# A change to a kernel

A Trainium2 kernel in raw Bass. Each change is traced through the code before it is run; then its result is given, and at the end why.

## The inputs

From the reference program:

~~~python
D_MODEL = 1024
BATCH = 1
SEQ = 512
DEPTH = 2
DEC_BATCH = 8
DEC_SEQ = 8
PAST_LEN = 4096
PAGE_SIZE = 128
HEAD_DIM = 64
HG_HEADS = 4
HG_DK = 64
HG_DV = 64
ATT_HEADS = 6
GLA_HEADS = 6
GLA_DK = 32
GLA_DV = 64
GLA_GATE_RANK = 16
GLA_TAU = 16.0
MIX_WIDTH = HG_HEADS * HG_DV + ATT_HEADS * HEAD_DIM + GLA_HEADS * GLA_DV
D_FF = 4 * D_MODEL
D_PLE = 256
ROPE_THETA = 500000.0
ROT_FRACTION = 4
DILATED_PATTERNS = ((128, 1), (512, 4), (2048, 16))
MAX_WINDOW = 2048
QUERY_BLOCK = 128
RECUR_CHUNK = 64
EPS = 1e-6
IN_SPLITS = (HG_HEADS * HG_DK, HG_HEADS * HG_DK, HG_HEADS * HG_DV, HG_HEADS * HG_DV,
             ATT_HEADS * HEAD_DIM, ATT_HEADS * HEAD_DIM, ATT_HEADS * HEAD_DIM,
             GLA_HEADS * GLA_DK, GLA_HEADS * GLA_DK, GLA_HEADS * GLA_DV, GLA_GATE_RANK, GLA_HEADS * GLA_DV)
D_IN = sum(IN_SPLITS)
kernel_name = 'hybrid_hgrn2_dilated_gla_decode_step'
_drawn_inputs = setup_inputs
def setup_inputs(seed: int = 0) -> dict:
    key = jax.random.key(seed)
    ks = jax.random.split(key, 24)
    f32 = jnp.float32
    win = min(MAX_WINDOW, PAST_LEN)
    def nrm(k, shape, scale):
        return jax.random.normal(k, shape, f32) * scale
    def gain(k, n):
        return 1.0 + 0.1 * jax.random.normal(k, (DEPTH, n), f32)
    return {
        'x_prompt': nrm(ks[0], (BATCH, SEQ, D_MODEL), 1.0),
        'x_sample': nrm(ks[1], (DEC_BATCH, DEC_SEQ, D_MODEL), 1.0),
        'state_hgrn': nrm(ks[2], (DEPTH, DEC_BATCH, HG_HEADS, HG_DK, HG_DV), 0.5),
        'state_gla': nrm(ks[3], (DEPTH, DEC_BATCH, GLA_HEADS, GLA_DK, GLA_DV), 0.5),
        'cache_k': nrm(ks[4], (DEPTH, DEC_BATCH, win, ATT_HEADS, HEAD_DIM), 1.0),
        'cache_v': nrm(ks[5], (DEPTH, DEC_BATCH, win, ATT_HEADS, HEAD_DIM), 1.0),
        'p_prompt': nrm(ks[6], (DEPTH, BATCH, SEQ, D_PLE), 1.0),
        'p_sample': nrm(ks[7], (DEPTH, DEC_BATCH, DEC_SEQ, D_PLE), 1.0),
        'norm_pre_mix': gain(ks[8], D_MODEL),
        'w_in': nrm(ks[9], (DEPTH, D_MODEL, D_IN), D_MODEL ** -0.5),
        'hgrn_lb': nrm(ks[10], (DEPTH, HG_HEADS * HG_DK), 0.5),
        'hgrn_norm': gain(ks[11], HG_HEADS * HG_DV),
        'attn_norm': gain(ks[12], ATT_HEADS * HEAD_DIM),
        'gla_w_gate2': nrm(ks[13], (DEPTH, GLA_GATE_RANK, GLA_HEADS * GLA_DK), GLA_GATE_RANK ** -0.5),
        'gla_b_gate': nrm(ks[14], (DEPTH, GLA_HEADS * GLA_DK), 0.1),
        'gla_norm': gain(ks[15], GLA_HEADS * GLA_DV),
        'w_out': nrm(ks[16], (DEPTH, MIX_WIDTH, D_MODEL), MIX_WIDTH ** -0.5),
        'norm_post_mix': gain(ks[17], D_MODEL),
        'norm_pre_mlp': gain(ks[18], D_MODEL),
        'w_up': nrm(ks[19], (DEPTH, D_MODEL, D_FF), D_MODEL ** -0.5),
        'w_down': nrm(ks[20], (DEPTH, D_FF, D_MODEL), D_FF ** -0.5),
        'norm_post_mlp': gain(ks[21], D_MODEL),
        'w_ple_gate': nrm(ks[22], (DEPTH, D_MODEL, D_MODEL), D_MODEL ** -0.5),
        'w_ple': nrm(ks[23], (DEPTH, D_PLE, D_MODEL), D_PLE ** -0.5),
    }
def setup_inputs(seed=0):
    import zlib
    import numpy as np
    out = dict(_drawn_inputs(seed))
    spreads = {}
    factors = {}
    for name, (base, spread) in spreads.items():
        noise = np.random.default_rng([zlib.crc32(name.encode()), seed]).standard_normal(out[name].shape)
        drawn = base * np.exp(spread * noise) if base else spread * noise
        out[name] = __import__('jax').numpy.asarray(drawn.astype(out[name].dtype))
    for name, factor in factors.items():
        out[name] = (out[name] * factor).astype(out[name].dtype)
    return out
~~~

## The kernel

This version passes the check below. Parts that the changes do not touch are left out, as marked.

~~~python
import math
from contextlib import ExitStack
import numpy as np
import concourse.bass as bass
from concourse import mybir
from concourse.alu_op_type import AluOpType as ALU
F32 = mybir.dt.float32
F32R = mybir.dt.float32r
U32 = mybir.dt.uint32
ACT = mybir.ActivationFunctionType
AX_X = mybir.AxisListType.X
P = 128
# ... lines 13 to 15 left out
T = SEQ + NEW
HALF = T // 2
# ... lines 18 to 86 left out
C_IDENT, C_ONES, C_HEADSUM, C_ROT = 0, P, 2 * P, 3 * P
# ... lines 88 to 96 left out
C_EPS = C_SCALE + 1
# ... lines 98 to 157 left out
        self.eng, self.sem, self.up, self.n = eng, sem, up, at(sem, 0)[1]
# ... lines 159 to 166 left out
def build(nc, x_t, consts, params, w_first, p_t, s0_in, w_units, ck, cv,
          y_out, kp_out, kn_out, vp_out, vn_out, ck_out, cv_out, sp_out, ss_out):
    with ExitStack() as ctx:
        def sb(name, cols):
            return ctx.enter_context(nc.sbuf_tensor(name, [P, cols], F32))
# ... lines 172 to 189 left out
        X = x_sb[:, :].rearrange("p (k t) -> p k t", k=KT)
        PT_IN = pt_sb[:, :].rearrange("p (k t) -> p k t", k=2)
        EBL = ebl_sb[:, :].rearrange("p (r c) -> p r c", r=4)
        IDENT, ONES = con[:, C_IDENT:C_IDENT + P], con[:, C_ONES:C_ONES + P]
        HEADSUM, ROT = con[:, C_HEADSUM:C_HEADSUM + P], con[:, C_ROT:C_ROT + P]
        COS, SIN, RESET = con[:, C_COS:C_COS + T], con[:, C_SIN:C_SIN + T], con[:, C_RESET:C_RESET + T]
        EPS_C = con[:, C_EPS:C_EPS + 1]
# ... lines 197 to 199 left out
        pair = [ctx.enter_context(nc.psum_tensor(f"pair{i}", [P, 2, 512], F32)) for i in range(4)]
        bank = [pair[i // 2][:, i % 2] for i in range(8)]
        def home(name):
            return pair[2 if name in APART else Q[name] % 2]
# ... lines 204 to 240 left out
        so_mm_h, so_read, rso_ready, pv_mm, pv_ev = (sem(n) for n in ("so_mm_h", "so_read", "rso_ready", "pv_mm", "pv_ev"))
# ... lines 242 to 249 left out
        total_of, before = {}, {}
        def up(s, n):
            total_of[s.num] = total_of.get(s.num, 0) + n
            return s, n
        def at(s, n):
            return s, before.get(s.num, 0) + n
# ... lines 256 to 320 left out
        for layer in range(DEPTH):
# ... lines 322 to 382 left out
            SQO = [X[:, 2 + i] for i in range(3)] + [PT_IN[:, i] for i in range(2)]
# ... lines 384 to 522 left out
            def _(pe):
                def claim(name):
# ... lines 525 to 527 left out
                    return pair[q % 2]
# ... lines 529 to 534 left out
                for half in range(2):
                    mm = nc.tensor.matmul(ps[:, half, 0:HALF], ONES, SUM_PRE[:, half * HALF:(half + 1) * HALF],
                                          start=True, stop=True)
                mm.then_inc(*up(lin_mm, 1))
                def steps(ps, wh, wl, k):
                    cols = slice(k * P, (k + 1) * P)
                    for half in range(2):
                        out, t = ps[:, half, 0:HALF], slice(half * HALF, (half + 1) * HALF)
# ... lines 543 to 558 left out
                for i, name in enumerate(IN1):
# ... lines 560 to 567 left out
                    if name == "hq0":
                        pe.wait_ge(*at(s_par0, 0))
                        pe.wait_ge(*at(lin_ev, Q["gq1"] + 1))
                        for z in range(2):
                            ps = claim(f"z{z}")
                            for half in range(2):
                                mm = nc.tensor.matmul(ps[:, half, 0:HALF], par[64:80, W_G2 + P * z:W_G2 + P * (z + 1)],
                                                      Q4[64:80, 3, half * HALF:(half + 1) * HALF], start=True, stop=True)
                            mm.then_inc(*up(lin_mm, 1))
                for g in range(2):
                    ps = claim(f"vs{g}")
                    for j in range(4):
                        i = R_V + 4 * g + j
                        pe.wait_ge(*at(w_split, i + 1))
                        for tt in (TT, 0, 1, 2, 3):
                            if g > 0 and j == 0 and tt < TT:
                                pe.wait_ge(*at(v_ev, tt + 1))
                            out = ps[:, 0, :] if tt == TT else bank[4 + tt]
# ... lines 586 to 595 left out
                def project(n, lo=0, hi=6 * KT):
# ... lines 597 to 601 left out
                    for m in range(lo, hi):
                        half, k, part = m // (3 * KT), m // 3 % KT, m % 3
                        out, t, cols = home(name)[:, half, 0:HALF], slice(half * HALF, (half + 1) * HALF), slice(k * P, (k + 1) * P)
# ... lines 605 to 612 left out
                def total(name, lhsT, tiles, ready):
                    ps = claim(name)
                    pe.wait_ge(*at(*ready))
                    for half in range(2):
                        for i, t in enumerate(tiles):
                            mm = nc.tensor.matmul(ps[:, half, 0:HALF], lhsT, t[:, half * HALF:(half + 1) * HALF],
                                                  start=i == 0, stop=i == len(tiles) - 1)
                    mm.then_inc(*up(lin_mm, 1))
                def turn_kd(tt):
# ... lines 622 to 624 left out
                    for r in range(4):
                        mm = nc.tensor.transpose(bank[4 + tt % 2][0:m, r * P:(r + 1) * P],
                                                 LV[0][:, r, tt * P:tt * P + m], IDENT)
                    mm.then_inc(*up(kdt_mm, 1))
                def chunks(tt):
# ... lines 630 to 633 left out
                    for h in range(HEADS + 2):
                        r, row, n = HEAD_AT[h] if h < HEADS else (3, 64 + 32 * (h - HEADS), 32)
                        for c in (2 * tt, 2 * tt + 1):
                            rows = slice(64 * (c % 2), 64 * (c % 2) + 64)
                            mm = nc.tensor.matmul(bank[4 + c % 4][row:row + n, r * 64:(r + 1) * 64],
# ... lines 639 to 643 left out
                def inter(i):
                    heads, b_ = (2 * i, 2 * i + 1), bank[4 + i % 2]
# ... lines 646 to 664 left out
                def sample_states(r):
# ... lines 666 to 669 left out
                    for h in range(HEADS):
                        if HEAD_AT[h][0] == r:
                            _, row, n = HEAD_AT[h]
                            pe.wait_ge(*at(vx_ready, h + 1))
                            nc.tensor.matmul(bank[6 + r % 2][row:row + n, :], KDT[0:NEW, TT, r * P + row:r * P + row + n],
# ... lines 675 to 707 left out
                def partners(i):
# ... lines 709 to 713 left out
                    for half in range(2):
                        mm = nc.tensor.matmul(pair[3][:, half, 0:HALF], ROT, ROTQK[:, i, half * HALF:(half + 1) * HALF],
                                              start=True, stop=True)
                    mm.then_inc(*up(rot_mm, 1))
                gi = si = 0
                for l in range(len(LEVELS)):
                    if l == 0:
                        pe.wait_ge(*at(in_ev, HEADS // 2))
                        pe.wait_ge(*at(us_ev, 4))
                        kq = (K4, Q4)
                    else:
                        pe.wait_ge(*at(lv_ready, l))
                        kq = (LV[l % 2], LV[l % 2])
                    for first in range(0, len(GROUPS), 2):
                        if l >= 4 and first >= 2:
                            partners(2 * (l - 4) + first // 4)
                        if first >= 2 and l < len(LEVELS) - 1:
                            project(5 + l, *((0, 18) if first == 2 else (18, 33)))
                        if gi >= 2:
                            pe.wait_ge(*at(lv_ev, gi))
                        couple, n_heads = GROUPS[first:first + 2], len(GROUPS[first])
                        for i in range(n_heads):
                            for c2 in range(TT):
                                for g, heads in enumerate(couple):
                                    r, row, n = HEAD_AT[heads[i]]
                                    w = taken(l)
                                    for o in (0, 64):
                                        t = slice((2 * c2 * CH) + o, (2 * c2 + 1) * CH + o)
                                        out = bank[4 + g][o:o + 64, (4 * i + c2) * w:(4 * i + c2 + 1) * w]
                                        mm = nc.tensor.matmul(split(out, l), kq[0][row:row + n, r, t],
                                                              late(kq[1][row:row + n, r, t], l), start=True, stop=True)
                                    if i == n_heads - 1 and c2 == TT - 1:
                                        mm.then_inc(*up(lv_mm, 1))
                        gi += 2
                        if l in SMALL:
                            if si >= 2:
                                pe.wait_ge(*at(ls_ev, si))
                            for i in range(n_heads):
                                for g, heads in enumerate(couple):
                                    r, row, n = HEAD_AT[heads[i]]
                                    w = taken(l)
                                    mm = nc.tensor.matmul(split(bank[6 + g][0:NEW, i * w:(i + 1) * w], l), kq[0][row:row + n, r, SEQ:T],
                                                          late(kq[1][row:row + n, r, SEQ:T], l), start=True, stop=True)
                                    if i == n_heads - 1:
                                        mm.then_inc(*up(ls_mm, 1))
                            si += 2
                    if l < len(LEVELS) - 1:
                        project(5 + l, 33)
                for t in range(5):
                    ev, od = bank[4 + 2 * (t % 2)], bank[5 + 2 * (t % 2)]
                    if t == 0:
                        pe.wait_ge(*at(lv_ev, gi))
                        pe.wait_ge(*at(ls_ev, si))
                        pe.wait_ge(*at(rot_ev, 6))
                    if t >= 2:
                        pe.wait_ge(*at(o_ready, t - 1))
                    for h in (2 * t, 2 * t + 1):
                        o = 64 * (h % 2)
                        nc.tensor.matmul(ev[o:o + 64, TT * CH:(TT + 1) * CH],
                                         V[0:NEW, TT, v_cols(h):v_cols(h) + 64], ATS[0:NEW, SLOT[h], :],
                                         start=True, stop=True)
                    for c in range(TT):
                        for par_, b_ in ((0, ev), (1, od)):
                            rows = slice(64 * par_, 64 * par_ + 64)
                            for h in (2 * t, 2 * t + 1):
                                o = 64 * (h % 2)
                                mm = nc.tensor.matmul(b_[o:o + 64, c * CH:(c + 1) * CH],
                                                      V[rows, c, v_cols(h):v_cols(h) + 64], AT[rows, SLOT[h], c, :],
                                                      start=True, stop=True)
                    mm.then_inc(*up(ia_mm, 1))
                def sum_o(i):
                    pe.wait_ge(*at(sqo, i + 1))
                    if i == 0:
                        pe.wait_ge(*at(o_ready, 4))
# ... lines 788 to 794 stand in the diff
                    c, qt = COUPLES[u]
                    if u == 0:
                        pe.wait_ge(*at(o_ready, 5))
                    else:
                        pe.wait_ge(*at(ps_max, 2 * u))
                    for hp in range(2):
                        rows = slice(64 * hp, 64 * hp + 64)
                        nc.tensor.matmul(bank[4 + hp][:, 0:(qt + 1) * P], ROTQK[rows, c, qt * P:(qt + 1) * P],
# ... lines 803 to 811 stand in the diff
                    mm.then_inc(*up(pt_mm, 1))
# ... lines 813 to 818 stand in the diff
                        for hp in range(2):
                            h, o = 2 * c + hp, 64 * hp
                            mm = nc.tensor.matmul(bank[7][o:o + 64, qt * P:(qt + 1) * P],
                                                  V[:, kt, 640 + 64 * h:704 + 64 * h], PTP[hp][:, kt * P:(kt + 1) * P],
                                                  start=kt == 0, stop=kt == qt)
                    if qt == 0:
                        mm.then_inc(*up(pv_mm, 1))
                def s_scores(r, j):
                    if r == 0 and j == 0:
                        pe.wait_ge(*at(qb_ready, 12))
                        pe.wait_ge(*at(rot_ready, 6))
                        pe.wait_ge(*at(rot_ev, 6))
                    elif j == 0:
                        pe.wait_ge(*at(sp_ev, r))
                        if r >= 2:
                            pe.wait_ge(*at(so_ev, r - 1))
                    if j == 0:
                        for i in range(2):
                            for t in range(ACROSS):
                                p, c = combination(r, t)
                                nc.tensor.matmul(bank[2][32 * t:32 * t + 32, 256:256 + NEW], QB[:, 2 * p + i, c, :],
                                                 ROTQK[:, 3 + c, SEQ:T], start=i == 0, stop=i == 1)
                    first = (2 * r + j) * ACROSS
                    for t in range(ACROSS):
                        pe.wait_ge(*at(k_landed[(first + t) % KBUF], 16 * ((first + t) // KBUF + 1)))
                    for n, (lo, w) in enumerate(((0, 512), (512, 512), (1024, 256))):
                        for t in range(ACROSS):
                            b, c = piece(first + t)
                            mm = nc.tensor.matmul(bank[n][32 * t:32 * t + 32, 0:w], QB[:, b, c, :],
                                                  KB[(first + t) % KBUF][:, lo:lo + w], start=j == 0, stop=j == 1)
                    mm.then_inc(*up(ss_mm, 1))
                def s_turn(r):
                    pe.wait_ge(*at(ss_exp, r + 1))
                    if r >= 1:
                        pe.wait_ge(*at(os_ev, r))
                    for k in range(KC):
                        b_, o = (bank[2 + k // 4], P * (k % 4)) if k < 8 else (bank[0], P * (k - 8))
                        nc.tensor.transpose(b_[:, o:o + P], SMS[:, k * P:(k + 1) * P], IDENT)
                    nc.tensor.transpose(bank[0][0:NEW, 2 * P:3 * P], SMS[:, KEYS:COLS], IDENT).then_inc(*up(sp_mm, 1))
# ... lines 858 to 863 stand in the diff
                    for k in range(KC):
                        for t in range(ACROSS):
                            nc.tensor.matmul(bank[3][32 * t:32 * t + 32, P * j:P * j + P], PTB[:, k, 32 * t:32 * t + 32],
                                             VB[v_slot(first + t)][:, k, :], start=k == 0, stop=False)
                    for t in range(ACROSS):
                        c = combination(r, t)[1]
                        mm = nc.tensor.matmul(bank[3][32 * t:32 * t + 32, P * j:P * j + P],
                                              PTB[0:NEW, KC, 32 * t:32 * t + 32],
                                              V[0:NEW, TT, 640 + P * c:640 + P * c + P], start=False, stop=True)
                    mm.then_inc(*up(so_mm, 1))
                def s_back(r):
                    pe.wait_ge(*at(os_ev, r + 1))
                    if r + 1 < ROUNDS:
                        pe.wait_ge(*at(ss_max, r + 2))
                    for j in range(2):
                        mm = nc.tensor.transpose(bank[1][:, P * j:P * j + P], OS[r % 2][:, P * j:P * j + P], IDENT)
                    mm.then_inc(*up(st_mm, 1))
                sum_o(0)
                s_scores(0, 0)
                sum_o(1)
                s_scores(0, 1)
# ... lines 885 to 891 stand in the diff
                        weigh(u - 1)
# ... lines 893 to 898 stand in the diff
                            s_back(p - 1)
                        s_turn(p)
                    elif slot == 1:
                        s_weigh(p, 0)
                    elif slot == 2:
                        if p + 1 < ROUNDS:
                            s_scores(p + 1, 0)
                            s_scores(p + 1, 1)
                    else:
                        s_weigh(p, 1)
                weigh(len(COUPLES) - 1)
                s_back(ROUNDS - 1)
                def out_steps(u, n):
                    name, k = f"out{u}", XORDER[n]
                    wh, wl = w_ahead(wah_sb, u), w_ahead(wal_sb, u)
                    cols = slice(k * P, (k + 1) * P)
                    for half in range(2):
                        out, t = home(name)[:, half, 0:HALF], slice(half * HALF, (half + 1) * HALF)
                        nc.tensor.matmul(out, wh[:, cols], OH[:, XPLACE[k], t], start=n == 0, stop=False)
                        nc.tensor.matmul(out, wh[:, cols], OL[:, XLPLACE[k], t], start=False, stop=False)
                        nc.tensor.matmul(out, wl[:, cols], OH[:, XPLACE[k], t], start=False, stop=False)
                claim("out0")
                pe.wait_ge(*at(os_ev, ROUNDS))
                pe.wait_ge(*at(w_split, I_OUT + AHEAD))
                pe.wait_ge(*at(x_split, KT + EARLY))
                out_steps(0, 0)
                out_steps(0, 1)
                total("sum_att", ONES, [SQA[:, i] for i in range(3)], (sqa, 4))
                pe.wait_ge(*at(ps_max, NU))
                for n in range(2, EARLY):
                    out_steps(0, n)
                for n in range(EARLY):
                    out_steps(1, n)
            @block.scalar
            def _(act):
                st = Steps(act, act_steps, up, at)
                A = nc.scalar.activation
                def two(ap):
                    return ap.rearrange("p (a t) -> p a t", a=2)
                def evac(name, dst, func=ACT.Copy, **kw):
                    act.wait_ge(*at(lin_mm, Q[name] + 1))
                    A(two(dst), home(name)[:, :, 0:HALF], func, **kw).then_inc(*up(lin_ev, 1))
                def leading(dst, src, done):
                    return A(dst, src, ACT.Copy).then_inc(*up(done, 1))
                def split_w(i):
                    if i < RAW:
                        act.wait_ge(*at(s_w0[i], 0))
                    else:
                        act.wait_ge(*at(w_landed[slot_of(i)], 16 * loads(i)))
                    if w_former(i) is not None:
                        act.wait_ge(*at(*used_up(w_former(i))))
                    leading(w_hi_part(i), raw(i), w_hi)
                nc.scalar.preload_act_table_set("natural_log_exp_and_others")
                if layer == 0:
                    act.wait_ge(s_con, 32)
                else:
                    act.wait_ge(*at(lin_mm, 0))
                split_w(0)
                act.wait_ge(*at(lin_mm, Q["sum_pre"] + 1))
                A(two(RS), pair[Q["sum_pre"] % 2][:, :, 0:HALF], ACT.Ln, scale=1.0 / D_MODEL, bias=EPS_C).then_inc(*up(lin_ev, 1))
                act.wait_ge(*at(lin_ev, Q["sum_pre"] + 1))
                A(RS, RS, ACT.Exp, scale=-0.5).then_inc(*up(rs_ready, 1))
                for k in range(KT):
                    act.wait_ge(*at(xn_ready, k + 1))
                    leading(XH[:, k], XN[:, k], x_hi)
                    if k in (0, 2):
                        split_w(1 + k // 2)
                act.wait_ge(*at(lb_exp, 1))
                A(LBT[:, 2:6], LBT[:, 2:6], ACT.Exp).then_inc(*up(lb_exp, 1))
                evac("hf0", proj["hf0"])
# ... lines 969 to 973 left out
                evac("gq1", proj["gq1"], scale=con[:, C_SCALE:C_SCALE + 1])
# ... lines 975 to 978 left out
                evac("z0", LV[1][:, 0], ACT.Identity, bias=par[:, W_B:W_B + 1])
                evac("z1", LV[1][:, 1], ACT.Identity, bias=par[:, W_B + 1:W_B + 2])
# ... lines 981 to 985 left out
                st.step(A(LV[1][:, 2:4], LV[1][:, 2:4], ACT.Exp, scale=-1.0))
                A(LV[1][:, 2:4], LV[1][:, 2:4], ACT.Ln, bias=1.0).then_inc(*up(z_log, 1))
                act.wait_ge(*at(f_ready, 1))
                A(LV[0][:, 0:2], LV[0][:, 0:2], ACT.Ln).then_inc(*up(g_ready, 1))
                evac("gq0", proj["gq0"], scale=32.0 ** -0.5)
# ... lines 991 to 1002 left out
                for g in range(2):
                    act.wait_ge(*at(v_used, 4 * (g + 1)))
                    A(V[0:NEW, TT, 512 * g:512 * g + 512], pair[Q[f"vs{g}"] % 2][P - NEW:P, 0, :], ACT.Copy).then_inc(*up(lin_ev, 1))
                    for tt in range(TT):
                        A(V[:, tt, 512 * g:512 * g + 512], bank[4 + tt], ACT.Copy).then_inc(*up(v_ev, 1))
                        if g == 0 and tt in (1, 3):
                            split_w(14 + tt // 2)
                    if g == 0:
                        split_w(16)
                st = Steps(act, act_steps_m, up, at)
                def rstd(name, dst, scale):
                    act.wait_ge(*at(lin_mm, Q[name] + 1))
                    A(two(dst), pair[Q[name] % 2][:, :, 0:HALF], ACT.Ln, scale=scale, bias=EPS_C).then_inc(*up(lin_ev, 1))
                    act.wait_ge(*at(lin_ev, Q[name] + 1))
                    A(dst, dst, ACT.Exp, scale=-0.5).then_inc(*up(rs_ready, 1))
                def kd_turned(tt):
                    m = P if tt < TT else NEW
                    act.wait_ge(*at(kdt_mm, tt + 1))
                    A(KDT[0:m, tt], bank[4 + tt % 2][0:m, :], ACT.Copy).then_inc(*up(kdt_ev, 1))
                def carried(i):
                    act.wait_ge(*at(in_mm, i + 1))
                    A(OI[:, i, CH:SEQ], bank[4 + i % 2][:, CH:SEQ], ACT.Copy)
                    A(OI[:, i, SEQ:T], bank[4 + i % 2][:, 0:NEW], ACT.Copy).then_inc(*up(in_ev, 1))
                def decays(l):
                    act.wait_ge(*at(lv_diff, l))
                    v = LV[l % 2] if l in SMALL else LV[l % 2][:, :, 0:SEQ]
                    A(v, v, ACT.Exp).then_inc(*up(lv_exp, 1))
                split_w(17)
                evac(IN2[0], proj[IN2[0]])
                kd_turned(0)
                kd_turned(1)
                split_w(18)
                kd_turned(2)
                kd_turned(3)
                evac(IN2[1], proj[IN2[1]])
                kd_turned(4)
                split_w(19)
                evac(IN2[2], proj[IN2[2]])
                split_w(20)
                carried(0)
                carried(1)
                evac(IN2[3], proj[IN2[3]])
                split_w(21)
                for i in range(2, HEADS // 2):
                    carried(i)
                evac(IN2[4], proj[IN2[4]])
                split_w(22)
                decays(1)
                act.wait_ge(*at(st_out, 32))
                act.wait_ge(*at(lin_ev, Q[IN2[4]] + 1))
                A(GATES[:, 0:2], PT_IN, ACT.Sigmoid).then_inc(*up(gate_sig, 1))
                A(GATES[:, 2:5], LV[0][:, 0:3], ACT.Sigmoid).then_inc(*up(gate_sig, 1))
                nc.scalar.preload_act_table_set("natural_log_exp_and_others")
                def partner(i):
                    act.wait_ge(*at(rot_mm, i + 1))
                    if i < 2:
                        act.wait_ge(*at(gate_ready, 1))
                    else:
                        act.wait_ge(*at(rot_ready, i - 1))
                    A(two(ROTMP[i % 2]), pair[3][:, :, 0:HALF], ACT.Copy).then_inc(*up(rot_ev, 1))
                for l in range(len(LEVELS)):
                    if 1 <= l < len(LEVELS) - 1:
                        decays(l + 1)
                    if l >= 4:
                        partner(2 * l - 8)
                        partner(2 * l - 7)
                    if l < len(LEVELS) - 1:
                        evac(IN2[5 + l], proj[IN2[5 + l]])
                    if R_IN2 + 7 + l < R_OUT:
                        split_w(R_IN2 + 7 + l)
                xo = [0, 1, 5, 6, 7]
                act.wait_ge(*at(lin_mm, Q[IN2[-1]] + 1))
                for i in range(5):
                    act.wait_ge(*at(o_ready, i + 1))
# ... lines 1077 to 1083 stand in the diff
                    A(sm, sm, ACT.Exp, scale=-1.0, bias=NMAX[:, i % 4:i % 4 + 1],
                      accum_out=SUM[:, i % 4:i % 4 + 1]).then_inc(*up(ps_exp, 1))
                def p_turned(i):
                    act.wait_ge(*at(pt_mm, i + 1))
                    A(PTP[i % 2][:, 0:width(i)], bank[6][:, 0:width(i)], ACT.Copy).then_inc(*up(pt_ev, 1))
                def p_out(c):
                    act.wait_ge(*at(pv_mm, c + 1))
                    act.wait_ge(*at(gate_ready, 6))
                    A(SQA[:, c, 0:SEQ], bank[7][:, :], ACT.Square).then_inc(*up(sqa, 1))
                    A(X[:, 2 + c, 0:SEQ], bank[7][:, :], ACT.Copy).then_inc(*up(pv_ev, 1))
                def s_exp(p):
                    act.wait_ge(*at(ss_max, p + 1))
                    A(SMS, SMS, ACT.Exp, scale=-1.0, bias=NMAXS[:, 2:3], accum_out=SUMS).then_inc(*up(ss_exp, 1))
                def s_turned(p):
                    act.wait_ge(*at(sp_mm, p + 1))
                    A(PTB[:, 0:8].rearrange("p (a k) m -> p a (k m)", a=2), pair[1][:, :, :], ACT.Copy)
                    A(PTB[:, 8:KC].rearrange("p k m -> p (k m)"), bank[0][:, 0:2 * P], ACT.Copy)
                    A(PTB[0:NEW, KC], bank[0][0:NEW, 2 * P:3 * P], ACT.Copy).then_inc(*up(sp_ev, 1))
                def s_outputs(p):
                    act.wait_ge(*at(so_mm, 2 * p + 2))
                    act.wait_ge(*at(ss_p, p + 1))
                    A(OS[p % 2], bank[3][:, 0:256], ACT.Copy, scale=RECS[:, p % 2:p % 2 + 1]).then_inc(*up(os_ev, 1))
                for i in range(3):
                    ln_o(i)
# ... lines 1108 to 1118 stand in the diff
                    p_turned(2 * u + 1)
                    if u + 1 < len(COUPLES):
                        p_exp(2 * u + 2)
                        p_exp(2 * u + 3)
                    if slot == 0:
                        s_turned(p)
                    if u == 0:
                        act.wait_ge(*at(so_read, 5))
                    for i in range(2 * u, min(2 * u + 2, 5)):
                        A(SQO[i], SQO[i], ACT.Exp, scale=-0.5).then_inc(*up(rso_ready, 1))
                    if slot == 3 and p + 1 < ROUNDS:
                        s_exp(p + 1)
                    if u == 8:
                        act.wait_ge(*at(ss_mm, 2 * ROUNDS))
                        act.wait_ge(*at(gate_ready, 7))
                    if 8 <= u < 11:
                        for k in XORDER[2 * (u - 8):min(2 * (u - 7), EARLY)]:
                            leading(OH[:, XPLACE[k]], X[:, k], x_hi)
                    if 9 <= u < 9 + AHEAD:
                        r = R_OUT + u - 9
                        act.wait_ge(*at(w_landed[slot_of(r)], 16 * loads(r)))
                        leading(w_ahead(wah_sb, u - 9), raw(r), w_hi)
                s_outputs(ROUNDS - 1)
                p_out(2)
                act.wait_ge(*at(so_ev, ROUNDS))
                A(SQA[:, :, SEQ:T], X[:, 2:5, SEQ:T], ACT.Square).then_inc(*up(sqa, 1))
                rstd("sum_att", RSA, 1.0 / 384)
                for n, k in enumerate(XORDER[EARLY:]):
                    act.wait_ge(*at(att_ready, n + 1))
                    leading(OH[:, XPLACE[k]], X[:, k], x_hi)
            @block.vector
            def _(dve):
                st = Steps(dve, dve_steps, up, at)
                tt_, ts_, stt = nc.vector.tensor_tensor, nc.vector.tensor_scalar, nc.vector.scalar_tensor_tensor
                def remainder(dst, src, hi, done):
                    return tt_(dst, src, hi.bitcast(F32), ALU.subtract).then_inc(*up(done, 1))
                def split_w(i):
                    dve.wait_ge(*at(w_hi, i + 1))
                    remainder(w_lo_part(i), raw(i), w_hi_part(i), w_split)
                dve.wait_ge(*at(s_par0, 0))
                st.step(tt_(LBT[:, 0:2], par[:, W_LB:W_LB + 2], par[:, W_LB + 2:W_LB + 4], ALU.max))
                st.mark(tt_(LBT[:, 2:4], par[:, W_LB:W_LB + 2], LBT[:, 0:2], ALU.subtract))
                tt_(LBT[:, 4:6], par[:, W_LB + 2:W_LB + 4], LBT[:, 0:2], ALU.subtract).then_inc(*up(lb_exp, 1))
                st.after(st.n)
                split_w(0)
                dve.wait_ge(*at(rs_ready, 1))
                for k in range(KT + 1):
                    if k < KT:
                        stt(XN[:, k], H[:, k], par[:, W_PRE + k:W_PRE + k + 1], RS, ALU.mult, ALU.mult).then_inc(*up(xn_ready, 1))
                    if k >= 1:
                        dve.wait_ge(*at(x_hi, k))
                        if k == 1:
                            dve.wait_ge(*at(h_saved, 0))
                        remainder(XL[:, k - 1], XN[:, k - 1], XH[:, k - 1], x_split)
                        if k in (1, 3):
                            split_w(1 + k // 2)
                dve.wait_ge(*at(lb_exp, 2))
                st.step(tt_(LBT[:, 6:8], LBT[:, 2:4], LBT[:, 4:6], ALU.add))
                st.step(nc.vector.reciprocal(LBT[:, 6:8], LBT[:, 6:8]))
                st.step(tt_(LBT[:, 6:8], LBT[:, 6:8], LBT[:, 4:6], ALU.mult))
                st.step(ts_(LB, LBT[:, 6:8], par[:, W_FLAG:W_FLAG + 1], None, ALU.mult))
                st.step(ts_(OMLB, LB, -1.0, 1.0, ALU.mult, ALU.add))
                split_w(3)
                dve.wait_ge(*at(hf_sig, 1))
                f = LV[0][:, 0:2]
                for i in range(2):
                    n = st.mark(ts_(f[:, i], f[:, i], OMLB[:, i:i + 1], LB[:, i:i + 1], ALU.mult, ALU.add))
                st.after(n)
                ts_(K4[:, 0:2], f, -1.0, 1.0, ALU.mult, ALU.add).then_inc(*up(f_ready, 1))
# ... lines 1188 to 1217 left out
                for c in range(NC):
                    add = bank[4 + c % 4][:, 0:256].rearrange("p (r v) -> p r v", r=4)
# ... lines 1220 to 1230 left out
                for r in range(4):
# ... lines 1232 to 1236 left out
                    tt_(s, s, bank[6 + r % 2][0:n, :].rearrange("p (b v) -> p b v", v=64), ALU.add).then_inc(*up(us_ev, 1))
# ... lines 1238 to 1245 left out
                def scale(l):
# ... lines 1247 to 1268 left out
                def pick(l):
                    nonlocal gi, si
                    mask = con[:, C_MASK + CH * l:C_MASK + CH * (l + 1)].bitcast(U32)
                    for g, heads in enumerate(GROUPS):
                        n, s = len(heads), FIRST_SLOT[g]
                        dve.wait_ge(*at(lv_mm, gi + 1))
                        pick_from(l, AT[:, s:s + n].rearrange("p s c t -> p (s c t)"), mask, 4 * n,
                                  bank[4 + gi % 2][:, 0:4 * n * taken(l)]).then_inc(*up(lv_ev, 1))
# ... lines 1277 to 1279 left out
                        if l in SMALL:
                            dve.wait_ge(*at(ls_mm, si + 1))
                            pick_from(l, ATS[0:NEW, s:s + n].rearrange("p s t -> p (s t)"), mask[0:NEW], n,
                                      bank[6 + si % 2][0:NEW, 0:n * taken(l)]).then_inc(*up(ls_ev, 1))
# ... lines 1284 to 1289 left out
                for l in range(1, len(LEVELS)):
                    pick(l - 1)
                    scale(l)
# ... lines 1293 to 1303 left out
                for t in range(5):
                    dve.wait_ge(*at(ia_mm, t + 1))
                    x = X[:, xo[t]]
                    for par_ in range(2):
                        o3 = x[:, 0:SEQ].rearrange("p (c a s) -> p a c s", a=2, s=CH)[:, par_]
                        i3 = OI[:, t, 0:SEQ].rearrange("p (c a s) -> p a c s", a=2, s=CH)[:, par_]
                        n = st.mark(tt_(o3, i3, bank[4 + 2 * (t % 2) + par_][:, 0:4 * CH].rearrange("p (c s) -> p c s", s=CH), ALU.add))
                    tt_(x[:, SEQ:T], OI[:, t, SEQ:T], bank[4 + 2 * (t % 2)][:, 4 * CH:5 * CH], ALU.add).then_inc(*up(o_ready, 1))
                def o_norm(i):
                    x = X[:, xo[i]]
                    dve.wait_ge(*at(rso_ready, i + 1))
                    st.step(stt(x, x, par[:, W_O + xo[i]:W_O + xo[i] + 1], SQO[i], ALU.mult, ALU.mult))
                    tt_(x, x, GATES[:, i], ALU.mult).then_inc(*up(gate_ready, 1))
                def low(out, scored, bias, before, least):
                    return nc.vector.tensor_tensor_reduce(out=out, in0=scored, in1=bias, scale=-0.125, scalar=before,
                                                          op0=ALU.add, op1=ALU.min, accum_out=least)
                def p_max(i):
# ... lines 1321 to 1324 left out
                    low(SMP[i % 4][:, 0:width(i)], bank[4 + i % 2][:, 0:width(i)],
# ... lines 1326 to 1331 left out
                def s_max(p):
# ... lines 1333 to 1335 left out
                    st.step(low(SMS[:, 0:1024], pair[0][:, :, :].rearrange("p a t -> p (a t)"),
                                con[:, C_SBIAS:C_SBIAS + 1024], -NEG * 100, NMAXS[:, 0:1]))
                    st.step(low(SMS[:, 1024:KEYS], bank[2][:, 0:256],
                                con[:, C_SBIAS + 1024:C_SBIAS + KEYS], NMAXS[:, 0:1], NMAXS[:, 1:2]))
                    low(SMS[:, KEYS:COLS], bank[2][:, 256:256 + NEW],
# ... lines 1341 to 1347 left out
                def s_out(r):
                    dve.wait_ge(*at(st_mm, r + 1))
                    turned = bank[1][:, 0:2 * (P + 16)].rearrange("p (j s) -> p j s", j=2)
# ... lines 1351 to 1449 left out
            def _(pe):
                def split_product(ps, i, xh, xl, done, ready=None, order=range(KT)):
                    pe.wait_ge(*at(w_split, i + 1))
                    wh, wl = w_part(wh_sb, i), w_part(wl_sb, i)
                    for n, k in enumerate(order):
# ... lines 1455 to 1457 left out
                        for half in range(2):
                            out, t = ps[:, half, 0:HALF], slice(half * HALF, (half + 1) * HALF)
# ... lines 1460 to 1463 left out
                def claim(name):
                    q = Q[name]
                    pe.wait_ge(*at(lin_ev, q - 1))
                    return pair[q % 2]
                def claim_side(name):
# ... lines 1469 to 1471 left out
                    return pair[2 + q % 2]
                def together(units, ready, then=None):
                    for s in range(KT + BEHIND[-1]):
# ... lines 1475 to 1478 left out
                        for (name, i), lag in zip(units, BEHIND):
# ... lines 1480 to 1485 left out
                            for half in range(2):
                                out, t = home(name)[:, half, 0:HALF], slice(half * HALF, (half + 1) * HALF)
# ... lines 1488 to 1492 left out
                def total(name, ready):
                    ps = pair[3] if name == "sum_mlp" else claim(name)
                    pe.wait_ge(*at(acc_ready, ready))
                    for half in range(2):
                        mm = nc.tensor.matmul(ps[:, half, 0:HALF], ONES, ACC[:, half * HALF:(half + 1) * HALF],
                                              start=True, stop=True)
                    mm.then_inc(*up(mlp_mm if name == "sum_mlp" else lin_mm, 1))
                for u in range(AHEAD):
                    wh, wl = w_ahead(wah_sb, u), w_ahead(wal_sb, u)
                    for n in range(EARLY, KT):
# ... lines 1503 to 1505 left out
                        for half in range(2):
                            out, t = home(f"out{u}")[:, half, 0:HALF], slice(half * HALF, (half + 1) * HALF)
# ... lines 1508 to 1511 left out
                for j in range(AHEAD, KT):
# ... lines 1513 to 1515 left out
                    for n, k in enumerate(XORDER):
                        cols = slice(k * P, (k + 1) * P)
                        for half in range(2):
                            out, t = ps[:, half, 0:HALF], slice(half * HALF, (half + 1) * HALF)
# ... lines 1520 to 1523 left out
                def ple(n):
# ... lines 1525 to 1528 left out
                    for half in range(2):
                        for k in range(2):
                            o = (2 * (n % 4) + k) * P
                            mm = nc.tensor.matmul(ps[:, half, 0:HALF], raw(r)[:, o:o + P],
                                                  PT_IN[:, k, half * HALF:(half + 1) * HALF], start=k == 0, stop=k == 1)
# ... lines 1534 to 1553 left out
                def half_product(ps, i, half, ks, xh, xl):
                    wh, wl, t = w_part(wh_sb, i), w_part(wl_sb, i), slice(half * HALF, (half + 1) * HALF)
                    out = ps[:, half, 0:HALF]
# ... lines 1557 to 1563 left out
                for j, name in enumerate(lasts):
# ... lines 1565 to 1569 left out
                    half_product(pair[2 + D[name] % 2], I_GATE - LAST + j, 0, range(KT), UH, UL).then_inc(*up(half_mm, 1))
                for j, name in enumerate(lasts):
                    if j == 2:
                        claim_side(name)
                    ps, i = pair[2 + D[name] % 2], I_GATE - LAST + j
                    if j == 0:
# ... lines 1576 to 1578 left out
                        nc.tensor.matmul(sums[:, 0, 0:HALF], ONES, ACC[:, 0:HALF], start=True, stop=True).then_inc(*up(half_sum, 1))
# ... lines 1580 to 1583 left out
                for half in range(2):
# ... lines 1585 to 1587 left out
                    for s in range(KT + BEHIND[-1]):
                        if half == 0 and s == 5:
                            pe.wait_ge(*at(acc_down, KT - 1 + LAST))
                            nc.tensor.matmul(sums[:, 1, 0:HALF], ONES, ACC[:, HALF:T], start=True, stop=True).then_inc(*up(lin_mm, 1))
# ... lines 1592 to 1603 left out
            def _(act):
                A = nc.scalar.activation
                def two(ap):
                    return ap.rearrange("p (a t) -> p a t", a=2)
# ... lines 1608 to 1618 left out
                def rstd(name):
                    act.wait_ge(*at(lin_mm, Q[name] + 1))
                    A(two(RS), pair[Q[name] % 2][:, :, 0:HALF], ACT.Ln, scale=1.0 / D_MODEL, bias=EPS_C).then_inc(*up(lin_ev, 1))
                    act.wait_ge(*at(lin_ev, Q[name] + 1))
                    A(RS, RS, ACT.Exp, scale=-0.5).then_inc(*up(rs_ready, 1))
                def rstd_mlp():
                    act.wait_ge(*at(mlp_mm, 1))
                    A(two(RS), pair[3][:, :, 0:HALF], ACT.Ln, scale=1.0 / D_MODEL, bias=EPS_C).then_inc(*up(mlp_read, 1))
                    act.wait_ge(*at(mlp_read, 1))
                    A(RS, RS, ACT.Exp, scale=-0.5).then_inc(*up(rs_ready, 1))
                def square(k, src, done, used):
                    if k >= 3:
                        act.wait_ge(*at(used, k - 2))
                    A(two(ACC if k == 0 else TMP[k % 2]), src, ACT.Square).then_inc(*up(done, 1))
# ... lines 1633 to 1635 left out
                for k in range(KT):
                    name = f"out{k}"
                    act.wait_ge(*at(lin_mm, Q[name] + 1))
                    ps = home(name)[:, :, 0:HALF]
                    square(k, ps, sq_mix, acc_mix)
                    A(two(Y[:, k]), ps, ACT.Copy).then_inc(*up(lin_ev, 1))
                    if k < KT - 1:
                        split_w(I_OUT + k + SPLITS)
                def ple(n):
                    act.wait_ge(*at(side_mm, n + 1))
                    A(two(PL[n]), pair[2 + n % 2][:, :, 0:HALF], ACT.Copy).then_inc(*up(side_ev, 1))
# ... lines 1647 to 1650 left out
                for k in range(KT):
# ... lines 1652 to 1654 left out
                    A(XH[:, k], H[:, k], ACT.Copy, scale=par[:, W_MLP + k:W_MLP + k + 1]).then_inc(*up(x_hi, 1))
# ... lines 1656 to 1659 left out
                for c in range(CHUNKS):
# ... lines 1661 to 1667 left out
                    for n in range(KT if c < CHUNKS - 1 else KT - LAST):
                        i, q = I_UP + 2 * KT * c + KT + n, D[f"down{c}{n}"]
                        if c == 0:
                            act.wait_ge(*at(side_mm, q + 1))
                            A(two(Y[:, n]), pair[2 + q % 2][:, :, 0:HALF], ACT.Copy).then_inc(*up(side_ev, 1))
                        split_w(i + SPLITS)
                        if c == CHUNKS - 1:
# ... lines 1675 to 1677 left out
                            square(n, two(Y[:, n]), sq_down, acc_down)
                def part(v, half):
                    return v[:, half * HALF:(half + 1) * HALF]
# ... lines 1681 to 1690 left out
                def rstd_half(half, read, done):
                    A(part(RS, half), home("sum_down")[:, half, 0:HALF], ACT.Ln, scale=1.0 / D_MODEL, bias=EPS_C).then_inc(*up(read[0], 1))
                    act.wait_ge(*at(*read))
                    A(part(RS, half), part(RS, half), ACT.Exp, scale=-0.5).then_inc(*up(done, 1))
# ... lines 1695 to 1721 left out
                for k in range(KT):
# ... lines 1723 to 1726 left out
                    A(two(TMP[k % 2]), home(name)[:, :, 0:HALF], ACT.Sigmoid).then_inc(*up(lin_ev, 1))
# ... lines 1728 to 1732 left out
            def _(dve):
# ... lines 1734 to 1749 left out
                def two(ap):
                    return ap.rearrange("p (a t) -> p a t", a=2)
# ... lines 1752 to 1783 left out
                for c in range(CHUNKS):
                    for j in range(KT):
# ... lines 1786 to 1788 left out
                        stt(two(t), home(f"up{g}")[:, :, 0:HALF], 0.0, two(RS), ALU.max, ALU.mult).then_inc(*up(lin_ev, 1))
# ... lines 1790 to 1792 left out
                    for n in range(KT if c < CHUNKS - 1 else KT - LAST):
                        i, q = I_UP + 2 * KT * c + KT + n, D[f"down{c}{n}"]
                        if c > 0:
                            dve.wait_ge(*at(side_ev, D[f"down{c - 1}{n}"] + 1))
                            dve.wait_ge(*at(side_mm, q + 1))
                            tt_(two(Y[:, n]), two(Y[:, n]), pair[2 + q % 2][:, :, 0:HALF], ALU.add).then_inc(*up(side_ev, 1))
# ... lines 1799 to 1801 left out
                def part(v, half):
                    return v[:, half * HALF:(half + 1) * HALF]
                def add_half(j, half):
# ... lines 1805 to 1812 left out
                    tt_(y, y, pair[2 + q % 2][:, half, 0:HALF], ALU.add).then_inc(*up(half_ev if half == 0 else side_ev, 1))
# ... lines 1814 to 1926 left out
        up, down = units(a["w_up"][l]), units(a["w_down"][l]).reshape(KT, CHUNKS, P, 1024)
# ... lines 1928 to 2004 left out
~~~

## The check

Each version is built for the chip and then run in the instruction-level simulator with its race detector on. The run must end, and the outputs must be finite and agree with the reference within bounds. A version can fail by a data race, a semaphore race, a deadlock, NaN or inf, wrong values, a read of memory that it has not written, or a refusal by the build. The simulator fills memory that was never written with NaN and refuses most reads of bytes that still belong to an earlier tile. The race detector takes semaphore waits and drains, with what follows from them, as order. Queue order serves between TensorE's matmuls and transposes, except in the row-tile case below; on another engine it does not order a compute instruction's write after an earlier compute instruction's read, whatever the distance. It also counts as data races, when nothing orders them, two engines on one PSUM bank and 32-partition quadrant, reads included; two matmuls from different row tiles of one tiling mode into one bank and quadrant; and two Pool instructions in which different Q7 cores both read or both write the same 16 partitions, the cores being counted from each operand's start partition. A wait on an engine's compute instruction covers its earlier compute instructions. Most reads of SBUF or PSUM bytes last written under another tensor's name are refused, padding included.

## Change 1, to the kernel above

~~~diff
--- before.py
+++ after.py
@@ -788,7 +788,7 @@
                     if i >= 1:
                         pe.wait_ge(*at(so_read, i))
                     for half in range(2):
-                        mm = nc.tensor.matmul(pair[3][:, half, 0:HALF], HEADSUM, SQO[i][:, half * HALF:(half + 1) * HALF],
+                        mm = nc.tensor.matmul(bank[(3, 7)[half]][:, 0:HALF], HEADSUM, SQO[i][:, half * HALF:(half + 1) * HALF],
                                               start=True, stop=True)
                     mm.then_inc(*up(so_mm_h, 1))
                 def scores(u):
@@ -803,9 +803,7 @@
                                          ROTQK[rows, 3 + c, 0:(qt + 1) * P], start=True, stop=True).then_inc(*up(ps_mm, 1))
                 def turn(i):
                     pe.wait_ge(*at(ps_p, i + 1))
-                    if i == 0:
-                        pe.wait_ge(*at(so_read, 5))
-                    else:
+                    if i >= 1:
                         pe.wait_ge(*at(pt_ev, i))
                     for kt in range(width(i) // P):
                         mm = nc.tensor.transpose(bank[6][:, kt * P:(kt + 1) * P], SMP[i % 4][:, kt * P:(kt + 1) * P], IDENT)
@@ -813,6 +811,8 @@
                 def weigh(u):
                     c, qt = COUPLES[u]
                     pe.wait_ge(*at(pt_ev, 2 * u + 2))
+                    if u == 0:
+                        pe.wait_ge(*at(so_read, 5))
                     if qt == TT - 1 and c >= 1:
                         pe.wait_ge(*at(pv_ev, c))
                     for kt in range(qt + 1):
@@ -858,6 +858,8 @@
                 def s_weigh(r, j):
                     if j == 0:
                         pe.wait_ge(*at(sp_ev, r + 1))
+                        if r == 0:
+                            pe.wait_ge(*at(so_read, 5))
                     first = (2 * r + j) * ACROSS
                     for t in range(ACROSS):
                         pe.wait_ge(*at(v_landed[v_slot(first + t)], 16 * v_turn(first + t)))
@@ -885,7 +887,6 @@
                 sum_o(2)
                 scores(0)
                 sum_o(3)
-                sum_o(4)
                 for u in range(len(COUPLES)):
                     p, slot = divmod(u, ACROSS)
                     if u >= 1:
@@ -893,6 +894,8 @@
                     turn(2 * u)
                     if u + 1 < len(COUPLES):
                         scores(u + 1)
+                    if u == 0:
+                        sum_o(4)
                     turn(2 * u + 1)
                     if slot == 0:
                         if p >= 1:
@@ -1077,7 +1080,8 @@
                     A(SQO[i], X[:, xo[i]], ACT.Square).then_inc(*up(sqo, 1))
                 def ln_o(i):
                     act.wait_ge(*at(so_mm_h, i + 1))
-                    A(two(SQO[i]), pair[3][:, :, 0:HALF], ACT.Ln, scale=1.0 / 64, bias=EPS_C).then_inc(*up(so_read, 1))
+                    A(SQO[i][:, 0:HALF], bank[3][:, 0:HALF], ACT.Ln, scale=1.0 / 64, bias=EPS_C)
+                    A(SQO[i][:, HALF:T], bank[7][:, 0:HALF], ACT.Ln, scale=1.0 / 64, bias=EPS_C).then_inc(*up(so_read, 1))
                 def p_exp(i):
                     act.wait_ge(*at(ps_max, i + 1))
                     sm = SMP[i % 4][:, 0:width(i)]
@@ -1108,11 +1112,12 @@
                 p_exp(0)
                 p_exp(1)
                 ln_o(3)
-                ln_o(4)
                 s_exp(0)
                 for u in range(len(COUPLES)):
                     p, slot = divmod(u, ACROSS)
                     p_turned(2 * u)
+                    if u == 0:
+                        ln_o(4)
                     if slot == 0 and p >= 1:
                         p_out(p - 1)
                         s_outputs(p - 1)
~~~

### Trace

1. The hunks, in order.
- `sum_o`: the two halves go to `bank[3]` and `bank[7]` instead of banks 6 and 7 of `pair[3]`. Each is `[P, HALF]`.
- `turn`: the wait `so_read >= 5` at i == 0 is removed. The `pt_ev` wait stays for i >= 1, and the target is still `bank[6]`.
- `weigh`: at u == 0 a wait for `so_read >= 5` is added before the writes to bank 7.
- `s_weigh`: at r == 0, j == 0 the same wait is added before the writes to bank 3.
- The PE main sequence: `sum_o(4)` moves from before the loop to u == 0, after `scores(1)` and before `turn(1)`.
- `ln_o`: one Ln over `pair[3]` becomes two Ln instructions, from banks 3 and 7. The increment of `so_read` sits on the second.
- The ACT sequence: `ln_o(4)` moves from before `s_exp(0)` to after `p_turned(0)` in u == 0.

2. Operands. SEQ is 512 and NEW is 64 (DEC_BATCH * DEC_SEQ), so T = 576 and HALF = 288. A matmul output of 288 fp32 is 1152 bytes, inside one 2 KiB bank. ScalarE may read PSUM as fp32. `SQO[i][:, 0:HALF]` and `SQO[i][:, HALF:T]` are the halves that `two(SQO[i])` covered. Half 0 goes to bank 3 and back to columns 0:288, half 1 to bank 7 and back to 288:576. The mapping agrees on both sides.

3. Who used bank 3 before `sum_o(0)`? Bank 3 is the second half of `pair[1]`, a home of the projections. The ACT evacuates them with `evac(IN2[5 + l], ...)`, all earlier on ACT than `A(SQO[i], X[:, xo[i]], ACT.Square).then_inc(*up(sqo, 1))`. The PE waits `sqo >= 1`, and a wait on an engine's compute instruction covers its earlier compute instructions. The ACT also waited `lin_mm` for `IN2[-1]`. The old contents are out.

4. Bank 7 before `sum_o(0)`: the last readers are the DVE adds of t = 3 (banks 6 and 7). `sum_o(0)` waits `o_ready >= 4`, so those are over. Step t = 4 uses banks 4 and 5.

5. Bank 3 between the sums. `s_scores(0, j)` writes banks 0, 1 and 2 with n = 0, 1, 2, and bank 2 columns 256 on. It does not touch bank 3. `scores` writes banks 4 and 5. Each `sum_o(i)` for i >= 1 waits `so_read >= i`. That increment is on the second Ln of `ln_o(i-1)` and covers the first Ln too, so both banks are drained before they are rewritten.

6. Does `turn(0)` still have a clean bank 6 without its old wait? The sums no longer write bank 6. Its last reader is the DVE add of t = 3, covered by `o_ready >= 4` in `sum_o(0)`. `turn(1)` waits `pt_ev >= 1`, the copy of `turn(0)`. Bank 6 closes.

7. Can the new waits hang? By hand:
- PE: ..., `sum_o(2)`, `scores(0)`, `sum_o(3)` (`so_read >= 3`), `turn(0)` (`ps_p >= 1`), `scores(1)` (`ps_max >= 2`), `sum_o(4)` (`sqo >= 5`, `so_read >= 4`), `turn(1)`.
- ACT: `ln_o(0..2)`, `p_exp(0)`, `p_exp(1)`, `ln_o(3)`, `s_exp(0)`, `p_turned(0)`, `ln_o(4)`.

`ln_o(3)` needs `so_mm_h >= 4` from `sum_o(3)`, already issued. `ln_o(4)` needs `so_mm_h >= 5`, which `sum_o(4)` gives after `so_read` 4. The Exp of SQO waits `so_read >= 5`, met by the ACT's own earlier instruction. The printed part shows no cycle. The DVE lines that raise `ps_p` and `ss_max` are left out, and nothing is concluded from their order.

8. Now the neighbours of the moved `sum_o(4)`. The order in u = 0, slot 0, p = 0 is `sum_o(4)`, `turn(1)`, then, as `slot == 0` and p is 0, no `s_back`, then `s_turn(0)`. What does `s_turn(0)` write?

`b_, o = (bank[2 + k // 4], P * (k % 4)) if k < 8 else (bank[0], P * (k - 8))`

For k = 0..3 it is bank 2, columns 0 to 511. For k = 4..7 it is bank 3, columns 0, 128, 256 and 384, all 128 partitions. k = 8 and 9 go to bank 0. So k = 4, 5 and 6 overwrite columns 0:288 of bank 3, where `sum_o(4)` left half 0 of its sum.

9. What makes `s_turn(0)` come after the read `A(SQO[i][:, 0:HALF], bank[3][:, 0:HALF], ACT.Ln, ...)` of i = 4? Its own waits are `ss_exp >= 1` and, only for r >= 1, `os_ev`. `ss_exp` 1 is raised by `s_exp(0)`, which stands before the loop on ACT, hence before `ln_o(4)`. It says nothing of a later instruction.

10. Could another wait of the PE between `sum_o(4)` and `s_turn(0)` cover it?
- `turn(1)` waits `pt_ev >= 1`, raised by `p_turned(0)`, the ACT instruction immediately before `ln_o(4)`. That does not cover it.
- `turn(1)` waits `ps_p >= 2`, raised on the DVE. The DVE could carry the order only after waiting on something at or past `ln_o(4)`. On ACT, what follows `ln_o(4)` is `p_turned(1)`, which needs `pt_mm >= 2`, i.e. `turn(1)` itself. `rso_ready` comes after it, so neither can precede `ps_p` 2 without a deadlock. What remains is `so_read` 5 itself, waited by the DVE before `ps_p` 2. Every printed use of `so_read` is on the PE or ACT; the DVE's body there is not fully printed.
- `so_read >= 5` is waited in `weigh(0)` and in `s_weigh(0, 0)`. Both run in u = 1, after `s_turn(0)`.

No printed edge orders the PE writes after the ACT read.

11. Was this covered before? The removed wait in `turn(0)` held the PE at `so_read` 5 ahead of `s_turn(0)`, and the sums then were in banks 6 and 7. Both protections go together in this change. The race is on the same bytes and, as the Trainium skill's PSUM page states, two engines on one bank and quadrant with no order are themselves a collision. ACT could be reading bank 3 while the transposes land, or could read transposed SMS values instead of the head sums.

12. Remaining places. `weigh(0)` writes bank 7 after `so_read` 5: closed. `s_weigh(0, 0)` writes bank 3 after `sp_ev` 1 and `so_read` 5: closed. `s_turned(0)` reads `pair[1]`, banks 2 and 3, after `sp_mm` 1, and stands later on ACT than `ln_o(4)`. That only guards the other direction.

13. Weighing. The shapes, the bank 6 handover, bank 7 and the progress of the waits all hold. The fault is `s_turn(0)` writing bank 3 with only `ss_exp >= 1` behind it, while `ln_o(4)` reads half 0 of its sum from bank 3. The two have no path between them in the printed code, so the race detector should report it whatever the timing. Wrong values could follow, but the race would be named first. The forecast is a data race on PSUM bank 3 between TensorE and ScalarE.

Verdict before the run: it fails with a data race (chance of passing: 4 in 100).

### Result

The version failed with a data race.

~~~text
PsumBankConflict: PSUM bank conflict (core 0): Activation READ(pair1) and the earlier PE WRITE(pair1) both use PSUM bank 3, partitions 0-31, and nothing orders them: the earlier instruction is PE instruction #2198 and engine Activation is only synchronized with PE instructions through #2186.
Prior Instruction I-2691 :  PE Matmult out=[dt.float32@pair1_set+896:[[1024, 128], [1, 128]]] in=[dt.float32@con_set:[[4682, 128], [1, 128]], dt.float32@tail_set+4736:[[12544, 128], [1, 128]]] start_tensor_calc=True stop_tensor_calc=True is_transpose=True tile_size=(128, 128) tile_position=(0, 0) 
Current Instruction I-3647 : ACT Activation wait:S[so_mm_h]>=5 out=[dt.float32@pt_set+576:[[1152, 128], [1, 288]]] in=[dt.float32@pair1_set+512:[[1024, 128], [1, 288]], dt.float32@con_set+4681:[[4682, 128], [1, 1]], 0.015625, 0] func=ActivationFunctionType.Ln 
~~~

## Trying a fix

Steps 8 to 10 found this. The PE write at `pair1` 896 is the k = 7 transpose of `s_turn(0)`; the ACT read at 512, waiting `so_mm_h` 5, is `ln_o(4)`, ordered after PE only through #2186, before #2198. `s_turn(0)` needs `so_read` 5 before its transposes; waiting there also covers later uses of both banks.

~~~diff
--- before.py
+++ after.py
@@ -850,4 +850,6 @@
                 def s_turn(r):
                     pe.wait_ge(*at(ss_exp, r + 1))
+                    if r == 0:
+                        pe.wait_ge(*at(so_read, 5))
                     if r >= 1:
                         pe.wait_ge(*at(os_ev, r))
~~~

Count 5 of `so_read` sits on the second Ln of `ln_o(4)` and covers the first, so the bank 3 read precedes every transpose of `s_turn(0)`. The wait cannot close a cycle: `ln_o(4)` needs `sum_o(4)`, issued earlier on PE, and `p_turned(0)`, fed by `turn(0)`. The remaining risk is a second fault the first one hid, such as a left-out DVE line that relied on the old order. The printed lines show none. Chance of passing: 90 in 100.

The patched version passed the check.

The run confirms that one wait before `s_turn(0)` closes the reported conflict and that no later fault shows; the patched version was not run on a chip. It cures the fault, and `turn(0)` stays free of the old wait. The transposes into banks 2 and 0 also wait for `ln_o(4)`. The waits in `weigh` and `s_weigh` now repeat order already given; no run removed them.

## Why change 1 failed

The deciding rule is in the message and in the Trainium skill's PSUM page: two engines may not use one bank and quadrant unordered. In the passing kernel the sums used `pair[3]`, which `s_turn(0)` does not write, and `turn(0)` waited `so_read >= 5` ahead of it. On a chip an overlap raises a collision error and spoils reads, and an early transpose destroys the sum; how often is not run.

The trace in hindsight. The forecast was right. Steps 8 to 10 decided it. The "same bytes" of step 11 hold for k = 4, 5 and 6, which cover columns 0:384 against the read's 0:288; the reported pair is the k = 7 transpose at columns 384:512, which conflicts by bank alone, the second ground that step gave. Step 10 left a doubt on left-out Vector lines, whether an unseen `so_read` wait came before `ps_p` 2; the result settles that nothing orders the pair. The passes given to banks 6 and 7 and to progress agree with the patched version passing with one wait added.

To carry over. When a PSUM result moves to another bank and its read moves later, list every access to the new bank by another engine, reads as well as writes, up to the next wait on that read, including those that reach it through an index such as `bank[2 + k // 4]`. A wait placed on two later writers does not protect against an earlier third.
